# A change to a kernel

A Trainium2 kernel in raw Bass. Each change is traced through the code before it is run; then its result is given, and at the end why.

## The inputs

From the reference program:

~~~python
D_MODEL = 1024
BATCH = 1
SEQ = 256
DEPTH = 1
CHUNK = 64
Q_BLOCK = 128
MIX_WIDTH = D_MODEL
POOL_WIDTH = MIX_WIDTH // 2
POOL_WINDOWS = (2, 4, 8, 16)
POOL_GROUPS = len(POOL_WINDOWS)
POOL_GROUP_DIM = POOL_WIDTH // POOL_GROUPS
ATTN_WIDTH = MIX_WIDTH - POOL_WIDTH
DIFF_HEAD_DIM = 64
V_HEAD_DIM = 2 * DIFF_HEAD_DIM
N_DIFF_HEADS = ATTN_WIDTH // V_HEAD_DIM
IN_WIDTH = POOL_WIDTH + 3 * ATTN_WIDTH
D_FF = 2816
CONV_WIDTH = 3
ROPE_THETA = 10000.0
EPS = 1e-6
D_MIX = 2 * D_MODEL
SSD_WIDTH = D_MIX // 2
SSD_HEAD_DIM = 64
SSD_HEADS = SSD_WIDTH // SSD_HEAD_DIM
SSD_GROUPS = 2
SSD_STATE = 128
SSD_CONV = 4
SSD_XBC = SSD_WIDTH + 2 * SSD_GROUPS * SSD_STATE
ML_WIDTH = D_MIX - SSD_WIDTH
ML_HEADS = 8
ML_HEAD_DIM = ML_WIDTH // ML_HEADS
ML_CONV = 4
IN_COLS = (SSD_WIDTH + SSD_XBC + SSD_HEADS) + (4 * ML_WIDTH + 2 * ML_HEADS)
MOE_GROUPS = 4
EXPERTS_PER_GROUP = 8
N_EXPERTS = MOE_GROUPS * EXPERTS_PER_GROUP
TOP_K = 2
D_EXPERT = D_MODEL // 2
STAB_INIT = -1e30
def setup_inputs(seed=0):
    out = dict(first_inputs(seed))
    for name, value in second_inputs(seed + 1).items():
        if name != "x":
            out[name + "_2"] = value
    return out
def setup_inputs(seed=0):
    import zlib
    import numpy as np
    out = dict(_drawn_inputs(seed))
    spreads = {}
    factors = {'lambda_k2': 4.926,
     'conv_b': 2.695,
     'ml_conv_b_2': 3.43,
     'ml_i_bias_2': 64.0,
     'ml_norm_w_2': 12.517,
     'router_e_b_2': 24.151,
     'norm_f_w_2': 8.023,
     'lambda_q1': 3.803,
     'ssd_conv_b_2': 4.544,
     'ssd_norm_w_2': 4.34,
     'norm2_w_2': 3.085,
     'router_g_b_2': 5.183}
    for name, (base, spread) in spreads.items():
        noise = np.random.default_rng([zlib.crc32(name.encode()), seed]).standard_normal(out[name].shape)
        drawn = base * np.exp(spread * noise) if base else spread * noise
        out[name] = __import__('jax').numpy.asarray(drawn.astype(out[name].dtype))
    for name, factor in factors.items():
        out[name] = (out[name] * factor).astype(out[name].dtype)
    return out
~~~

## The kernel

This version passes the check below. Parts that the changes do not touch are left out, as marked.

~~~python
from contextlib import ExitStack
import numpy as np
import concourse.bass as bass
from concourse import mybir
P = 128
T = 2
S = 256
D = 1024
ALU = mybir.AluOpType
ACT = mybir.ActivationFunctionType
F32 = mybir.dt.float32
F32R = mybir.dt.float32r
# ... lines 13 to 19 left out
HL = 3
PC = 2048
NT = 5
NS = 128 * NT
# ... lines 24 to 61 left out
        for part in range(2):
# ... lines 63 to 88 left out
NSC = 64 ** -0.5
# ... lines 90 to 92 left out
def numbered(names):
    return {n: i + 1 for i, n in enumerate(names)}
COL = numbered([(s, j) for s in ("mix", "attn", "ffn", "n1", "ssd0", "ssd1", "ml0", "ml1")
                for j in range(4 if s in ("mix", "ffn", "n1") else 2)])
P_CUM = numbered(["sums", "turned", "max"])
V_CUM = numbered(["bias", "rows", "max", "nmx"])
# ... lines 99 to 107 stand in the diff
MLS = [4, 5, 4, 5, 4, 5, 4, 4]
MLY = [5, 4, 5, 4, 5, 4, 5, 5]
MIXB = [2, 3, 5, 7]
SPB = {1: 0, 2: 4}
GATB = [7, 0, 1, 2, 3, 4, 5, 6]
# ... lines 113 to 116 left out
X_COLS = numbered([(c, t) for c in range(2) for t in range(T)])
X_ADDS = numbered([(n, t) for n in ("wm0", "wm1", "we0", "we1") for t in range(T)])
FT0 = numbered([("up", g) for g in range(NG)] + [("xbc", c) for c in range(6)]
# ... lines 120 to 138 left out
PI = {n: i for i, n in enumerate(PIECES)}
# ... lines 140 to 166 left out
        self.sem, self.n = sem, 0
    def up(self):
        self.n += 1
        return self.sem
def bc(ap, *shape):
    return ap.broadcast_to(list(shape))
def build(nc, a, out):
    ctx = ExitStack()
    with ctx:
        def sb(name, *shape, dt=F32):
            return ctx.enter_context(nc.sbuf_tensor(name, [P, *shape], dt))
        def sem(name):
            return ctx.enter_context(nc.semaphore("s_" + name))
        raw = [sb(f"raw{i}", PC) for i in range(RAW)]
        WH = [sb(f"WH{i}", PC, dt=F32R) for i in range(HL)]
        WL = [sb(f"WL{i}", PC, dt=F32R) for i in range(HL)]
        HTH, HTL = sb("HTH", 8, S, dt=F32R), sb("HTL", 8, S, dt=F32R)
        MXH, MXL = sb("MXH", 8, S, dt=F32R), sb("MXL", 8, S, dt=F32R)
# ... lines 185 to 188 left out
        X = sb("X", T, D)
        H = sb("H", T, D)
        TMP = sb("TMP", 2, 512)
        CV = sb("CV", 4, S)
# ... lines 193 to 195 left out
        bank = [ctx.enter_context(nc.psum_tensor(f"bank{i}", [P, 512], F32)) for i in range(8)]
# ... lines 197 to 202 left out
        cvf = CV[:, :, :].rearrange("p a b -> p (a b)")
        def const(name, n, at=0):
            return cn[:, CN[name] + at:CN[name] + at + n]
# ... lines 206 to 216 left out
        ss, rs = small(2), small(2)
        posf = small(2)
        lm = small(6)
        mx, nm, sums, rc, cc, esq = small(4), small(8), small(16), small(2), small(2), small(8)
# ... lines 221 to 224 left out
        AV, ADT, LF = small(16), AL[:, :, 0:16], AL[:, :, 16:24]
        gss, grs = small(4), small(4)
        nmt, nmx, den = (small(16).rearrange("p (t h) -> p t h", t=T) for _ in range(3))
        vmean, dsq, va = (small(16).rearrange("p (g t h) -> p g t h", g=2, t=T) for _ in range(3))
# ... lines 229 to 234 stand in the diff
        ang, kk, kc = (XBCT[:, 0, 64 * i:64 * i + 64].rearrange("p (t f) -> p t f", t=T) for i in range(3))
        sin, cos = (XBCT[:, 1, 64 * i:64 * i + 64].rearrange("p (t f) -> p t f", t=T) for i in range(2))
        QKR = ZZ
        RT8 = XS.rearrange("p t (i s) -> p (t i) s", s=S)
# ... lines 239 to 241 left out
        mask = MXH[:, 4:6, :].rearrange("p a b -> p (a b)")
# ... lines 243 to 253 left out
        QKT = big(9216, 8, S)
        DD = [big(384 * i, 384) for i in range(2)]
        ST = [big(768 + 384 * i, 384) for i in range(2)]
        YM = XS
# ... lines 258 to 264 stand in the diff
            n = int(np.prod(shape))
            v = RB[:, rb_at[0]:rb_at[0] + n]
            rb_at[0] += n
# ... lines 268 to 273 stand in the diff
        topq, topi = rb(T, 32), rb(T, 1)
        rb_at[0] -= T * 33
        CR, OI = rb(4, 32), rb(2, 32)
        cnt, Gf = DTv.rearrange("p t c -> p (t c)"), G.rearrange("p t c -> p (t c)")
        t1, lim, pad, top, first = Gf[:, 0:32], Gf[:, 32:37], Gf[:, 37:41], Gf[:, 41:43], Gf[:, 43:44].bitcast(I32)
        FL, US, EQ, TB = rb(32, NT), rb(32 * NT), rb(32 * NT), rb(4)
        MM = el
        rank = CR[:, 2:4, :]
        off, inc = OI[:, 0, :], OI[:, 1, :]
        H2H, H2L = (v[:, :, :].rearrange("p (t a) b -> p t (a b)", t=T) for v in (MXH, MXL))
        def by_row(v):
# ... lines 285 to 290 stand in the diff
        YACC = [big(8 * NS + 512 * NT * i, NT, 512) for i in range(2)]
        GM, EQg = (v.rearrange("p (a b) -> p a b", a=NT) for v in (US, EQ))
        GMf = GM.rearrange("p a b -> p (a b)")
        XCH, XCL = ([v[:, 4 * i:4 * i + 4, :].rearrange("p a (b c) -> p (a b) c", c=128) for i in range(2)]
                    for v in (MXH, MXL))
        XC0 = [HTL[:, 4 * i:4 * i + 4, :].rearrange("p a (b c) -> p (a b) c", c=128) for i in range(2)]
        def xc_of(u):
            return XC0 if u == 0 else (XCH[u % 2], XCL[u % 2])
        hidden = HTH[:, 0:6, :].rearrange("p a b -> p (a b)").rearrange("p (i k c) -> p i k c", i=4, k=3)
        HIH, HIL = ([hidden[:, o + i] for i in range(2)] for o in (0, 2))
        SG = [cvf[:, i * 512:(i + 1) * 512] for i in range(2)]
        GU = [(0, 1), (2, 3)]
# ... lines 303 to 323 left out
        d_cn, d_cn2, d_pt, d_pos, d_br, d_pa, d_pw, d_gb, d_wsm, d_iota, d_wrt, d_gbf, d_out = (
            sem("d_" + n) for n in ("cn", "cn2", "pt", "pos", "br", "pa", "pw", "gb", "wsm", "iota", "wrt", "gbf",
                                    "out"))
        d_raw = [sem(f"d_raw{i}") for i in range(RAW)]
        p_used, p_cols, p_tok0, p_rt, p_score, p_pmean, p_pmix, p_prob, p_av, p_ft0, p_sp, p_spT, p_cb, p_xsT, p_cum = (
            sem("p_" + n) for n in ("used", "cols", "tok0", "rt", "score", "pmean", "pmix", "prob", "av", "ft0", "sp",
                                    "spT", "cb", "xsT", "cum"))
        p_xt, p_seg, p_y, p_mld, p_mls, p_mlT, p_mlv, p_route, p_gat, p_selT, p_hidT, p_back = (
            sem("p_" + n) for n in ("xt", "seg", "y", "mld", "mls", "mlT", "mlv", "route", "gat", "selT", "hidT", "back"))
        a_wh, a_sq, a_h1, a_mask, a_colh, a_rot, a_vcp, a_pcp, a_rtc, a_lam, a_ex, a_atc, a_pmc, a_pmh, a_osq, a_upi, a_sil, \
            a_uph = (sem("a_" + n) for n in ("wh", "sq", "h1", "mask", "colh", "rot", "vcp", "pcp", "rtc", "lam", "ex", "atc",
                                             "pmc", "pmh", "osq", "upi", "sil", "uph"))
# ... lines 336 to 346 stand in the diff
                                                  "gz", "gn", "cum", "mn", "sv", "gh", "xa"))
        v_xtl, v_route, v_sel, v_xst, v_gm, v_xc, v_gs, v_hid, v_hil, v_yg, v_yl, v_xg, v_fo = (
# ... lines 349 to 354 stand in the diff
                if i >= RAW:
                    e.wait_ge(p_used if is_mixed(i - RAW) else v_wl, i - RAW + 1)
                dst = raw[i % RAW][:, :].rearrange("p (k n) -> p k n", k=src.shape[1])
                e.dma_start(dst, src).then_inc(d_raw[i % RAW], 16)
# ... lines 359 to 363 left out
            for t in range(T):
                e.dma_start(X[:, t, :], a["x"][t * P:(t + 1) * P, :]).then_inc(d_x[t], 16)
# ... lines 366 to 385 left out
            e.dma_start(iota, a["iota"].partition_broadcast(P)).then_inc(d_iota, 16)
# ... lines 387 to 411 left out
            e.wait_ge(v_route, V_ROUTE["first"])
            load_unit(0)
            e.wait_ge(v_route, V_ROUTE["units"])
# ... lines 415 to 419 left out
            e.dma_start(out[0:P, :], X[:, 0, :]).then_inc(d_out, 16)
            e.wait_ge(a_fo, 1)
# ... lines 422 to 425 left out
        def scalar(e):
            own = Count(own_a)
            def split(i):
                if i >= HL:
                    e.wait_ge(p_used, i - HL + 1)
                e.wait_ge(d_raw[i % RAW], 16 * (i // RAW + 1))
                n = PC // 2 if is_mixed(i) else PC
                e.activation(WH[i % HL][:, 0:n], raw[i % RAW][:, 0:n], ACT.Copy).then_inc(a_wh, 1)
            def square(name, t, sem_x, x0):
                e.wait_ge(sem_x, x0)
                if SQ[name, t] > 1:
                    e.wait_ge(a_sq, SQ[name, t] - 1)
                e.activation(cvf, X[:, t, :], ACT.Square, accum_out=ss[:, t:t + 1]).then_inc(a_sq, 1)
# ... lines 439 to 444 left out
            def columns(name, gname, k0, banks, dh, part=None):
                for j, w in enumerate(banks):
# ... lines 447 to 449 left out
                    for i in range(2):
                        k = k0 + 2 * j + i
                        e.activation(dh[:, 2 * j + i, :], bank[w][:, i * 256:(i + 1) * 256], ACT.Copy,
                                     scale=ptcol(gname, k)).then_inc(a_colh, 1)
# ... lines 454 to 489 left out
            def soft(h):
                for n in range(2):
# ... lines 492 to 495 left out
                    for i, (c0, c1) in enumerate(HALF_C):
                        s = 4 * h + 2 * n + i
                        e.activation(sx[:, c0:c1], bank[w][:, c0:c1], ACT.Exp, bias=nm[:, m + i:m + i + 1],
                                     scale=NSC, accum_out=sums[:, s:s + 1]).then_inc(a_ex, 1)
# ... lines 500 to 505 left out
            def pool_hi(g):
                e.wait_ge(p_pmix, g + 1)
                e.activation(MXH[:, g, :], bank[MIXB[g]][:, 0:256], ACT.Copy,
                             scale=ptcol("pool_scale", g)).then_inc(a_pmh, 1)
# ... lines 510 to 575 left out
            def conv(kind, c, banks, between=None):
                cw, cb, n = (("ssd_conv_w_2", "ssd_conv_b_2", 12) if kind == "xbc"
                             else ("ml_conv_w_2", "ml_conv_b_2", 16))
                for f in range(2):
# ... lines 580 to 592 left out
                    e.activation(u, bank[banks[f]][:, 0:256], ACT.Identity, bias=ptcol(cb, j),
                                 scale=ptcol(cw, 3 * n + j)).then_inc(a_cvi, 1)
# ... lines 595 to 623 left out
            for t in range(T):
                for b in range(2):
                    e.wait_ge(p_xsT, 2 * t + b + 1)
                    e.activation(XS[:, t, b * 512:(b + 1) * 512], bank[4 + b][:, :], ACT.Copy).then_inc(a_xsc, 1)
            e.wait_ge(p_cb, 2)
            e.wait_ge(d_cn2, 16)
            e.activation(esel, cn[0:48, CN["esel"]:CN["esel"] + 24], ACT.Copy).then_inc(a_cum, 1)
            e.activation(ident_r, ident, ACT.Copy).then_inc(a_cum, 1)
            e.activation(neg_r, const("neg", 384), ACT.Copy).then_inc(a_cum, 1)
            e.wait_ge(p_cum, P_CUM["turned"])
            e.activation(rowsT, bank[1][0:48, 0:256], ACT.Copy).then_inc(a_cum, 1)
            z_job(1)
            def gated_squares(g):
                for t in range(T):
# ... lines 638 to 641 left out
                    e.activation(cvf[:, t * 512:(t + 1) * 512], XS[:, t, g * 512:(g + 1) * 512], ACT.Square,
                                 accum_out=gss[:, k:k + 1]).then_inc(a_gsq, 1)
            fill = [(n, kh) for n in ("v0", "v1", "o0", "o1") for kh in range(2)]
            for pair, (n, kh) in enumerate(fill):
# ... lines 646 to 650 left out
                for t in range(T if kh else 0):
                    evac(n, t, PI[n, 1])
                    if n[0] == "v":
                        for i in range(4):
                            m = e.activation(VV[:, t, (4 * c + i) * 128:(4 * c + i + 1) * 128],
                                             bank[6 + t][:, i * 128:(i + 1) * 128], ACT.Copy,
                                             accum_out=vmean[:, c, t, i:i + 1])
                        m.then_inc(a_vv, 1)
                    else:
                        e.activation(OG[:, t, c * 512:(c + 1) * 512], bank[6 + t][:, :], ACT.Copy).then_inc(a_og, 1)
# ... lines 661 to 674 left out
            def ml_turned(h):
# ... lines 676 to 678 left out
                e.activation(ST[h % 2], bank[MLY[h]][:, 0:384], ACT.Copy).then_inc(a_stc, 1)
            def value_squares(g):
                e.wait_ge(p_mlv, 4 * g + 4)
                for t in range(T):
                    e.activation(TMP[:, t, :], bank[2 * t + g][:, :], ACT.Square).then_inc(a_csq, 1)
# ... lines 684 to 687 left out
            for h in range(8):
# ... lines 689 to 697 left out
                elif h == 3:
                    e.wait_ge(a_og, 4)
                    e.activation(OG, OG, ACT.Tanh, scale=0.5).then_inc(a_ogt, 1)
                elif h == 4:
                    value_squares(0)
                elif h == 6:
                    columns("ml0", "ml_norm_w_2", 0, (0, 2), HTH[:, 0:4, :])
            value_squares(1)
            split(PI["wm1", 0] + 2)
            split(PI["wm1", 1] + 2)
            split(PI["we", 0, 0] + 2)
            columns("ml1", "ml_norm_w_2", 4, (0, 2), HTH[:, 4:8, :])
            split(PI["we", 1, 0] + 2)
            e.wait_ge(g_wr, 8)
            e.activation(wsh[:, 0:288], wr_norm, ACT.Copy).then_inc(a_whs, 1)
            def x_columns(c, t):
                k = X_COLS[c, t]
# ... lines 715 to 733 stand in the diff
            e.activation(dm, dm, ACT.Exp).then_inc(a_route, 1)
            split(NP)
            split(NP + 1)
            def gathered(k, half):
                e.wait_ge(p_gat, 8 * half + k + 1)
                e.activation(XST[k // 4][:, k % 4, half * (NS // 2):(half + 1) * (NS // 2)], bank[GATB[k]][:, 0:NS // 2],
                             ACT.Copy, scale=ptcol("norm2_by_row", k)).then_inc(a_xst, 1)
            for k in range(8):
                gathered(k, 0)
            e.wait_ge(a_xst, 8)
            for i in range(2):
                e.activation(XC0[0][:, 4 * i:4 * i + 4, :], XST[i][:, :, 0:128], ACT.Copy).then_inc(a_xch, 1)
# ... lines 746 to 748 left out
            e.wait_ge(v_route, V_ROUTE["units"])
            count = e.value_load(TBI[0:1, 3:4], min_val=0, max_val=UNITS)
            tile = {}
            def load_tile(u):
                tile[u] = e.value_load(TBI[u:u + 1, 1:2], min_val=0, max_val=NT - 1)
            def features(u):
                for i in range(2):
# ... lines 756 to 768 stand in the diff
                n = min(4, 2 * NT - 4 * j)
                e.wait_ge(p_selT, j + 1)
                e.activation(SELT[:, 2 * j:2 * j + n // 2, :].rearrange("p a b -> p (a b)"),
                             bank[SELB[j]][:, 0:128 * n], ACT.Copy).then_inc(a_selT, 1)
            def turn_hidden(u):
                e.wait_ge(p_hidT, u + 1)
# ... lines 775 to 787 stand in the diff
                    split(i + 1)
                turn_hidden(u - 1)
                split(i + 2)
                split(i + 3)
# ... lines 792 to 798 stand in the diff
                i = unit_base(u + 1)
                split(i)
                turn_hidden(u)
                split(i + 1)
                e.activation(sel_last.unsqueeze(1), SELT[:, bass.ds(tile[u], 1), :], ACT.Copy).then_inc(a_selL, 1)
                e.wait_ge(v_yg, 2 * u)
                for n, (j, hf) in enumerate(EARLY):
                    e.activation(back_parts(u, n)[0], YACC[hf][:, j, :], ACT.Copy).then_inc(a_yh, 1)
                e.wait_ge(p_used, i + 2)
                for n, (j, hf) in enumerate(LATE, 8):
                    y = YACC[hf][:, j, :] if j < NT else bank[GU[(u + 1) % 2][hf]][:, :]
                    e.activation(back_parts(u, n)[0], y, ACT.Copy).then_inc(a_yh, 1)
# ... lines 811 to 823 left out
            e.activation(cvf, X[:, 0, :], ACT.Square, accum_out=ss[:, 0:1]).then_inc(a_sq, 1)
            for hf in range(2):
                e.wait_ge(v_xadd, 11 + hf)
                e.activation(SG[hf], X[:, 1, hf * 512:(hf + 1) * 512], ACT.Square,
                             accum_out=(ss, rs)[hf][:, 1:2]).then_inc(a_sq, 1)
            e.wait_ge(v_xg, 2)
            e.wait_ge(g_rstd, RSTD["out", 1])
            e.activation(TMP[:, 0, :], TMP[:, 0, :], ACT.Copy, scale=rs[:, 1:2]).then_inc(a_fo, 1)
        def vector(e):
            own = Count(own_v)
            def split(i):
# ... lines 835 to 837 left out
                e.tensor_tensor(l, r, h.bitcast(F32), ALU.subtract).then_inc(v_wl, 1)
            def mean_eps(dst, src, n):
                return e.tensor_scalar(dst, src, 1.0 / n, EPS, ALU.mult, ALU.add)
            def means(name):
                for t in range(T):
                    e.wait_ge(a_sq, SQ[name, t])
                    mean_eps(rs[:, t:t + 1], ss[:, t:t + 1], D).then_inc(v_ms, 1)
            def row0(name):
                means(name)
                e.wait_ge(g_rstd, RSTD[name, 0])
                e.tensor_scalar(H[:, 0, :], X[:, 0, :], rs[:, 0:1], None, ALU.mult).then_inc(v_h0, 1)
            def columns(name, gname, k0, banks, dh, dl, part=None):
                for j, w in enumerate(banks):
# ... lines 851 to 858 left out
                    m.then_inc(v_coll, 1)
            def evac(name, t, piece):
                if t == 0:
                    e.wait_ge(p_tok0, TOK0[name])
                else:
                    e.wait_ge(p_used, piece + 1)
# ... lines 865 to 871 left out
            e.tensor_tensor(WL[0][:, 0:PC // 2], raw[0][:, 0:PC // 2], WH[0][:, 0:PC // 2].bitcast(F32),
                            ALU.subtract).then_inc(v_w0, 1)
            e.wait_ge(a_wh, 1)
            e.tensor_tensor(WL[0][:, PC // 2:PC], raw[0][:, PC // 2:PC], WH[0][:, PC // 2:PC].bitcast(F32),
                            ALU.subtract).then_inc(v_wl, 1)
# ... lines 877 to 909 left out
            def rope(c, t):
# ... lines 911 to 1149 left out
            for pair in range(8):
# ... lines 1151 to 1163 left out
                if pair == 1:
# ... lines 1165 to 1168 left out
                    e.tensor_tensor(nmt, nmx, CS[:, :, 16:24], ALU.subtract).then_inc(v_cum, 1)
# ... lines 1170 to 1187 left out
            def x_add(name, t, w, c, piece):
                xv = X[:, t, c * 512:(c + 1) * 512]
                evac(name, t, piece)
                e.tensor_tensor(xv, bank[w][:, :], xv, ALU.add).then_inc(v_xa, 1)
            def head_scales(g):
# ... lines 1193 to 1212 left out
                e.scalar_tensor_tensor(out=va[:, g], in0=va[:, g], scalar=4.0 / 128, in1=dsq[:, g], op0=ALU.mult,
                                       op1=ALU.add).then_inc(v_ms, 1)
            def scale_heads(g):
                e.wait_ge(g_rstd, RSTD[f"ml{g}"])
                for t in range(T):
                    yv = heads4(YM, t, g)
                    e.tensor_tensor(yv, yv, bc(va[:, g, t, :].unsqueeze(2), P, 4, 128), ALU.mult).then_inc(v_gh, 1)
# ... lines 1220 to 1238 left out
            split(PI["wm1", 1] + 2)
            scale_heads(1)
            for t in range(T):
                x_add("wm1", t, 6 + t, 1, PI["wm1", 1])
            split(PI["we", 0, 0] + 2)
            columns("ml1", "ml_norm_w_2", 4, (0, 2), HTH[:, 4:8, :], HTL[:, 4:8, :])
            split(PI["we", 1, 0] + 2)
            e.wait_ge(a_whs, 2)
            e.tensor_tensor(wsl[:, 0:288], wr_norm, wsh[:, 0:288].bitcast(F32), ALU.subtract).then_inc(v_wsl, 1)
            def x_columns(c, t):
                e.wait_ge(a_xth, X_COLS[c, t])
                h, l = (v[:, :, t * 128:(t + 1) * 128] for v in xcols[c])
# ... lines 1251 to 1268 stand in the diff
                e.scalar_tensor_tensor(out=L[:, t, :], in0=bank[5][:, t * 64:t * 64 + 36], scalar=rs[:, t:t + 1],
                                       in1=brow("router_g_b_2", 36), op0=ALU.mult, op1=ALU.add).then_inc(own.up(), 1)
            def bt(v, n):
# ... lines 1272 to 1278 stand in the diff
                after()
                e.tensor_tensor(eq, vals, bt(mval, n), ALU.is_ge).then_inc(own.up(), 1)
                after()
                e.scalar_tensor_tensor(out=eq, in0=eq, scalar=-100.0, in1=bc(iot.unsqueeze(1), P, T, n),
                                       op0=ALU.mult, op1=ALU.add).then_inc(own.up(), 1)
# ... lines 1284 to 1299 stand in the diff
                                   op1=ALU.add).then_inc(own.up(), 1)
            top1(el, 32, const("iota", 32, 4), m2_, oh2)
# ... lines 1302 to 1312 stand in the diff
            e.tensor_tensor(cnt, CR[:, 0, :], CR[:, 1, :], ALU.add).then_inc(own.up(), 1)
            after()
            e.scalar_tensor_tensor(out=t1, in0=cnt, scalar=0.0, in1=const("desc", 32), op0=ALU.is_gt,
                                   op1=ALU.mult).then_inc(own.up(), 1)
# ... lines 1317 to 1321 left out
            e.tensor_scalar(first, top[:, 0:1], -1.0, 32.0, ALU.mult, ALU.add).then_inc(v_route, 1)
            e.tensor_tensor(off, inc, cnt, ALU.subtract).then_inc(own.up(), 1)
# ... lines 1324 to 1336 left out
            e.scalar_tensor_tensor(out=pad, in0=lim[:, 0:NT - 1], scalar=128.0, in1=lim[:, 1:NT], op0=ALU.add,
                                   op1=ALU.subtract).then_inc(own.up(), 1)
# ... lines 1339 to 1343 left out
            e.tensor_tensor(shift, shift, bc(pad.unsqueeze(1), P, 32, NT - 1), ALU.mult).then_inc(own.up(), 1)
# ... lines 1345 to 1349 left out
            e.tensor_tensor(rank, rank, bc(off.unsqueeze(1), P, T, 32), ALU.add).then_inc(own.up(), 1)
            for ohx, px in ((oh1, pos), (oh2, pos2)):
                after()
                e.tensor_tensor(MM, ohx, rank, ALU.mult).then_inc(own.up(), 1)
                after()
                e.reduce_sum(px, MM, AX).then_inc(own.up(), 1)
            e.wait_ge(d_iota, 16)
            for half in range(2):
                hs = slice(half * (NS // 2), (half + 1) * (NS // 2))
                for t in range(T):
                    after()
                    e.tensor_scalar(SEL[:, t, hs], iota[:, hs], pos[:, t:t + 1], None, ALU.is_equal).then_inc(own.up(), 1)
                for t in range(T):
# ... lines 1363 to 1369 stand in the diff
            FLf = FL.rearrange("p a b -> p (a b)")
            EQ4 = EQ.rearrange("p (a b) -> p a b", a=32)
            e.tensor_tensor(FL, o4, lo, ALU.max).then_inc(own.up(), 1)
            e.wait_ge(own.sem, own.n - 1)
            e.tensor_tensor(EQ4, i4, hi, ALU.min).then_inc(own.up(), 1)
            after()
            e.tensor_tensor(FL, EQ4, FL, ALU.is_gt).then_inc(own.up(), 1)
            after()
            e.tensor_tensor_scan(US, bc(ones[:, 0:1], P, 32 * NT), FLf, 0.0, ALU.mult, ALU.add).then_inc(own.up(), 1)
            after()
            e.scalar_tensor_tensor(out=EQ, in0=US, scalar=const("up1", 1), in1=FLf, op0=ALU.is_equal,
                                   op1=ALU.mult).then_inc(own.up(), 1)
            e.tensor_copy(TB[:, 3:4], US[:, 32 * NT - 1:32 * NT]).then_inc(own.up(), 1)
            for i, code_name in enumerate(("ecode", "tcode")):
                after()
                e.tensor_tensor(FLf, EQ, const(code_name, 32 * NT), ALU.mult).then_inc(own.up(), 1)
# ... lines 1386 to 1391 left out
            e.tensor_copy(TBI, TB).then_inc(v_route, 1)
            split(NP)
            e.wait_ge(a_xch, 2)
# ... lines 1395 to 1398 left out
            def gathered(k):
                e.wait_ge(p_gat, 8 + k + 1)
                e.tensor_scalar(XST[k // 4][:, k % 4, NS // 2:NS], bank[GATB[k]][:, 0:NS // 2], ptcol("norm2_by_row", k),
# ... lines 1402 to 1407 left out
            e.wait_ge(a_route, A_ROUTE["dm"])
            e.reduce_sum(gsum, ge2, AX).then_inc(own.up(), 1)
            e.tensor_scalar(g1, dm, 1.0, None, ALU.add).then_inc(own.up(), 1)
            after()
            e.tensor_tensor(g1, g1, gsum, ALU.mult).then_inc(own.up(), 1)
# ... lines 1413 to 1424 stand in the diff
            sl = bc(const("slot", NT).unsqueeze(2), P, NT, 32)
# ... lines 1426 to 1433 stand in the diff
            e.tensor_tensor(GM, GM, EQg, ALU.mult).then_inc(own.up(), 1)
            after()
            e.wait_ge(v_route, V_ROUTE["units"])
# ... lines 1437 to 1441 left out
            def gate_column(u):
                e.tensor_copy(gs[u % 2], GMf[:, bass.ds(code[u], 1)]).then_inc(v_gs, 1)
            def gate_hidden(u):
                e.wait_ge(p_used, unit_base(u) + 4)
                e.wait_ge(a_sg, u + 1)
# ... lines 1447 to 1449 left out
            def features_low(u):
                e.wait_ge(a_xch, 2 * u + 2)
# ... lines 1452 to 1468 left out
            def gather_y(u):
                for hf in range(2):
# ... lines 1471 to 1473 left out
                    e.tensor_tensor(yv, bank[YB[hf]][:, :].unsqueeze(1), yv, ALU.add).then_inc(v_yg, 1)
            def turn_hidden(u):
                e.wait_ge(a_tmpc, u + 1)
                if u > 1:
                    e.wait_ge(p_used, unit_base(u))
                e.tensor_tensor(HIL[u % 2], bank[TBK][:, 0:384].rearrange("p (k c) -> p k c", k=3),
                                HIH[u % 2].bitcast(F32), ALU.subtract).then_inc(v_hil, 1)
            def unit(u):
# ... lines 1482 to 1492 left out
                if u > 1:
                    e.wait_ge(p_used, unit_base(u - 1) + 6)
# ... lines 1495 to 1500 left out
            def last_unit(u):
# ... lines 1502 to 1504 left out
                e.wait_ge(p_used, unit_base(u) + 6)
                gather_y(u - 1)
                split(i + 1)
                for n, (j, hf) in enumerate(EARLY):
                    h, l = back_parts(u, n)
                    e.wait_ge(a_yh, n + 1)
                    e.tensor_tensor(l, YACC[hf][:, j, :], h.bitcast(F32), ALU.subtract).then_inc(v_yl, 1)
                for n, (j, hf) in enumerate(LATE, 8):
                    y = YACC[hf][:, j, :] if j < NT else bank[GU[(u + 1) % 2][hf]][:, :]
                    h, l = back_parts(u, n)
                    e.wait_ge(a_yh, n + 1)
                    e.tensor_tensor(l, y, h.bitcast(F32), ALU.subtract).then_inc(v_yl, 1)
# ... lines 1517 to 1595 left out
        def tensor(e):
# ... lines 1597 to 1600 left out
            def warm(n, w):
                for _ in range(n):
                    e.matmul(bank[w][:, 0:128], ident, ident, start=True, stop=True)
# ... lines 1604 to 1627 left out
            def tok_half(lh, ll, i, kh, banks, free=(), tok0=False, cols=None, ready=None, between=None):
                wh, wl = piece(i, 4)
# ... lines 1630 to 1646 left out
            def feature_tiles(i, banks, c, free, half, between=None, cols=None):
                wh, wl = piece(i, 8)
# ... lines 1649 to 1756 left out
            for g in range(NG + 1):
# ... lines 1758 to 1763 left out
                if g:
                    wh, wl = piece(PI["down", g - 1], 2)
                    for f in range(2):
                        j, s = 2 * (g - 1) + f, 2 * ((g - 1) % 2) + f
                        e.wait_ge(v_mxl, j + 1)
                        for t in range(T):
                            for hf in range(2):
                                ts, hs = slice(t * 128, (t + 1) * 128), slice(hf * 512, (hf + 1) * 512)
# ... lines 1772 to 1917 left out
            e.wait_ge(v_coll, COL["ssd1", 1])
            for h in range(8):
# ... lines 1920 to 1922 left out
                else:
                    k = CVT["mk", 3, 0]
                    tok_half(MXH, MXL, PI["wm0", h - 6], h - 6, (6, 7), () if h > 6 else ((v_cvt, k), (v_cvt, k + 1)),
# ... lines 1926 to 1929 left out
            tok_half(MXH, MXL, PI["wm1", 0], 0, (6, 7), ((v_xa, 1), (v_xa, 2)), between=lambda: ml_v(7))
            tok_half(MXH, MXL, PI["wm1", 1], 1, (6, 7), tok0=True)
            e.wait_ge(v_coll, COL["ml0", 1])
            tok_half(HTH, HTL, PI["we", 0, 0], 0, (4, 5), ((v_sv, 8), (a_stc, 8)))
            tok_half(HTH, HTL, PI["we", 1, 0], 0, (6, 7), ((v_xa, 3), (v_xa, 4)))
            columns(YM[:, :, 512:1024], (0, 2), ((v_gh, 3), (v_gh, 4)), ((v_coll, COL["ml0", 0]), (v_coll, COL["ml0", 1])))
            e.wait_ge(v_coll, COL["ml1", 1])
# ... lines 1937 to 1957 stand in the diff
            bw, MMf = bank[6], MM.rearrange("p t e -> p (t e)")
# ... lines 1959 to 1989 stand in the diff
                        tau, t = 2 * j + i // 2, i % 2
                        m = e.transpose(bank[w][:, i * 128:(i + 1) * 128],
                                        SEL[:, t, tau * 128:(tau + 1) * 128].bitcast(F32), ident)
                    m.then_inc(p_selT, 1)
            def turn_hidden(u):
# ... lines 1995 to 1997 left out
                for k in range(4):
                    m = e.transpose(bank[TBK][:, k * 128:(k + 1) * 128], SG[u % 2][:, k:512:4], ident)
                m.then_inc(p_hidT, 1)
            def down(u, i, banks=YB):
                e.wait_ge(v_hil, u + 1)
                for k in range(3):
                    if k % 2 == 0:
                        wh, wl = piece(i + k // 2, 2)
                    for hf in range(2):
                        hs = slice(hf * 512, (hf + 1) * 512)
                        if k == 0 and banks == YB:
                            e.wait_ge(*((v_yg, 2 * u - 1 + hf) if u else (a_selT, 3)))
                        m = three(bank[banks[hf]][:, :], HIH[u % 2][:, k, :], HIL[u % 2][:, k, :], wh[:, k % 2, hs],
                                  wl[:, k % 2, hs], k == 0, False)
                    if k == 1:
                        m.then_inc(p_used, 1)
# ... lines 2014 to 2017 left out
                m.then_inc(p_used, 1)
            def unit(u):
# ... lines 2020 to 2024 left out
                for b in range(2):
                    if u > 1 and b == 0:
                        e.wait_ge(a_sg, u - 1)
# ... lines 2028 to 2031 left out
                    elif u == 0:
                        gate_matrix()
                        e.wait_ge(a_xst, 10)
                    for kh in range(2):
                        wh, wl = piece(i, 4)
# ... lines 2037 to 2039 left out
                        m.then_inc(p_used, 1)
# ... lines 2041 to 2045 left out
            e.wait_ge(v_route, V_ROUTE["units"])
# ... lines 2047 to 2055 left out
            def last_unit(u):
# ... lines 2057 to 2059 left out
                e.wait_ge(a_selL, 1)
# ... lines 2061 to 2117 left out
~~~

## The check

Each version is built for the chip and then run in the instruction-level simulator with its race detector on. The run must end, and the outputs must be finite and agree with the reference within bounds. A version can fail by a data race, a semaphore race, a deadlock, NaN or inf, wrong values, a read of memory that it has not written, or a refusal by the build. The simulator fills memory that was never written with NaN and refuses most reads of bytes that still belong to an earlier tile. The race detector takes semaphore waits and drains, with what follows from them, as order. Queue order serves between TensorE's matmuls and transposes, except in the row-tile case below; on another engine it does not order a compute instruction's write after an earlier compute instruction's read, whatever the distance. It also counts as data races, when nothing orders them, two engines on one PSUM bank and 32-partition quadrant, reads included; two matmuls from different row tiles of one tiling mode into one bank and quadrant; and two Pool instructions in which different Q7 cores both read or both write the same 16 partitions, the cores being counted from each operand's start partition. A wait on an engine's compute instruction covers its earlier compute instructions. Most reads of SBUF or PSUM bytes last written under another tensor's name are refused, padding included.

## Change 1, to the kernel above

~~~diff
--- before.py
+++ after.py
@@ -99,9 +99,10 @@
 A_CUM = numbered(["sel", "ident", "neg", "rows"])
 RSTD = numbered([(s, t) for s in ("mix", "attn", "ffn", "fin", "n1") for t in range(T)]
                 + ["ssd0", "ssd1", "ml0", "ml1"] + [(s, t) for s in ("n2", "out") for t in range(T)])
-SQ = numbered([(s, t) for s in ("mix", "ffn", "fin", "n1", "n2") for t in range(T)] + [("out", i) for i in range(3)])
-V_ROUTE = numbered(["ge2", "mm", "dm", "h2l", "first", "units", "gates"])
-A_ROUTE = numbered(["h2h", "ge2", "dm"])
+SQ = numbered([(s, t) for s in ("mix", "ffn", "fin", "n1") for t in range(T)]
+              + [("n2", c, t) for c in range(2) for t in range(T)] + [("out", i) for i in range(3)])
+V_ROUTE = numbered(["ge2", "mm", "dm", "first", "units", "gates"])
+A_ROUTE = numbered(["ge2", "dm"])
 P_ROUTE = numbered(["counts", "gates"])
 HROW = numbered(["ffn", "n1"])
 TOK0 = numbered(["q", "k", "v", "p", "z0", "z1", "v0", "v1", "o0", "o1", "wm0", "wm1", "we0", "we1"])
@@ -229,6 +230,7 @@
         TBI = small(4).bitcast(I32)
         gs = [small(1) for _ in range(2)]
         IG = G[:, :, 16:24]
+        ssh, rsu, rsS = gss[:, 0:2], [grs[:, i:i + 1] for i in range(2)], vmean.rearrange("p g t h -> p (g t h)")[:, 0:NT]
         ZZ, XBCT, XS, VV = big(0, T, D), big(2048, 12, S), big(5120, T, D), big(7168, T, D)
         pool_a = BIG[:, 9216:10752]
         pool_w = BIG[:, 10752:11264].rearrange("p (g c) -> p g c", g=4)
@@ -258,7 +260,8 @@
         gbf = H[:, 0, :]
         iota = big(10240, NS)
         wr_raw, wr_norm = big(4096, 288), big(4384, 288)
-        xcols = [[v[:, o:o + 4, :] for v in vs] for vs, o in (((MXH, MXL), 4), ((HTH, HTL), 0))]
+        xcols = [[v[PI["we", 1, 0] % HL][:, 0:4 * S].rearrange("p (k s) -> p k s", k=4) for v in (WH, WL)],
+                 [v[:, 0:4, :] for v in (HTH, HTL)]]
         RB = H[:, 1, :]
         rb_at = [0]
         def rb(*shape):
@@ -268,6 +271,7 @@
             assert rb_at[0] <= 1024
             return v.rearrange("p (a b) -> p a b", a=shape[0]) if len(shape) == 2 else v
         L = rb(T, 36)
+        GX = L.rearrange("p t c -> p (t c)")[:, 0:33 * T].rearrange("p (t c) -> p t c", t=T)
         goh, ge2 = rb(T, 4), rb(T, 4)
         oh1, oh2, el = rb(T, 32), rb(T, 32), rb(T, 32)
         gmx, gsum, m1_, m2_, dm, g1, g2, pos, pos2 = (rb(2) for _ in range(9))
@@ -285,6 +289,9 @@
             return v.rearrange("q (p k) -> q k p", k=8)
         def in_rows(v):
             return v.rearrange("q (k p) -> q k p", k=8)
+        def row_halves(v, t, c):
+            ps = slice(c * 64, (c + 1) * 64)
+            return by_row(X[:, t, :])[:, :, ps], in_rows(v[:, t, :])[:, :, ps]
         SEL = HTH[:, 0:NT, :].rearrange("p a b -> p (a b)").rearrange("p (t s) -> p t s", t=T)
         SELT = HTL[:, 0:NT, :]
         XST = [big(4 * NS * i, 4, NS) for i in range(2)]
@@ -336,11 +343,11 @@
         a_cvi, a_cvs, a_cth, a_whs, a_sptv, a_ln, a_aexp, a_zs, a_xsc, a_sege, a_vv, a_og, a_gsq, a_emx, a_stc, a_ogt, \
             a_nexp, a_csq, a_cum = (sem("a_" + n) for n in ("cvi", "cvs", "cth", "whs", "sptv", "ln", "aexp", "zs", "xsc",
                                                      "sege", "vv", "og", "gsq", "emx", "stc", "ogt", "nexp", "csq", "cum"))
-        a_xth, a_route, a_xst, a_selT, a_xch, a_sg, a_hih, a_tmpc, a_yh, a_selL, a_fo = (
-            sem("a_" + n) for n in ("xth", "route", "xst", "selT", "xch", "sg", "hih", "tmpc", "yh", "selL", "fo"))
-        v_wl, v_ms, v_h0, v_coll, v_ang, v_ropm, v_rope, v_lam, v_nm, v_rec, v_sm, v_pml, v_ors, v_on, \
+        a_xth, a_route, a_xst, a_selT, a_xch, a_sg, a_tmpc, a_yh, a_selL, a_fo = (
+            sem("a_" + n) for n in ("xth", "route", "xst", "selT", "xch", "sg", "tmpc", "yh", "selL", "fo"))
+        v_wl, v_ms, v_h0, v_coll, v_ang, v_ropm, v_rope, v_lam, v_nm, v_sm, v_pml, v_ors, v_on, \
             v_xadd, v_upg, v_upt, v_upm, v_mxl, v_fx = (
-                sem("v_" + n) for n in ("wl", "ms", "h0", "coll", "ang", "ropm", "rope", "lam", "nm", "rec",
+                sem("v_" + n) for n in ("wl", "ms", "h0", "coll", "ang", "ropm", "rope", "lam", "nm",
                                         "sm", "pml", "ors", "on", "xadd", "upg", "upt", "upm", "mxl", "fx"))
         v_cvt, v_qk, v_wsl, v_gv, v_lem, v_lf, v_adt, v_cbv, v_xd, v_ww, v_gz, v_gn, v_cum, v_mn, v_sv, \
             v_gh, v_xa = (sem("v_" + n) for n in ("cvt", "qk", "wsl", "gv", "lem", "lf", "adt", "cbv", "xd", "ww",
@@ -349,6 +356,7 @@
             sem("v_" + n) for n in ("xtl", "route", "sel", "xst", "gm", "xc", "gs", "hid", "hil", "yg", "yl", "xg", "fo"))
         g_rstd, g_xsd, g_vm, g_vc, g_wr, g_yz = (sem("g_" + n) for n in ("rstd", "xsd", "vm", "vc", "wr", "yz"))
         own_v, own_a = (sem("own_" + n) for n in "va")
+        a_rh, v_rl, a_rsu = sem("a_rh"), sem("v_rl"), sem("a_rsu")
         a_w0, v_w0 = sem("a_w0"), sem("v_w0")
         def sync(e):
             def load_piece(i, src):
@@ -715,19 +723,28 @@
                 e.wait_ge(p_xt, k)
                 e.activation(xcols[c][0][:, :, t * 128:(t + 1) * 128],
                              bank[2 * c + t][:, :].rearrange("p (k s) -> p k s", k=4), ACT.Copy).then_inc(a_xth, 1)
+            def half_squares(c, t):
+                e.wait_ge(v_xa, X_ADDS[f"we{c}", t])
+                e.wait_ge(a_sq, SQ["n2", c, t] - 1)
+                e.activation(cvf[:, 0:512], X[:, t, c * 512:(c + 1) * 512], ACT.Square,
+                             accum_out=(ssh, ss)[c][:, t:t + 1]).then_inc(a_sq, 1)
+            def rows_high(c, t):
+                x, h = row_halves(H2H, t, c)
+                e.activation(h, x, ACT.Copy).then_inc(a_rh, 1)
+            e.wait_ge(p_used, PI["wm1", 1] + 1)
+            for t in range(T):
+                half_squares(0, t)
+                rows_high(0, t)
             x_columns(0, 0)
             x_columns(0, 1)
-            for t in range(T):
-                x_columns(1, t)
-                e.wait_ge(v_xa, X_ADDS["we1", t])
-                e.wait_ge(a_sq, SQ["n2", t] - 1)
-                e.activation(cvf, X[:, t, :], ACT.Square, accum_out=ss[:, t:t + 1]).then_inc(a_sq, 1)
+            half_squares(1, 0)
+            x_columns(1, 0)
+            x_columns(1, 1)
+            half_squares(1, 1)
+            rows_high(1, 0)
+            rows_high(1, 1)
             e.wait_ge(p_sp, 2)
             e.activation(TMP[0:36, 1, 0:256], bank[4][0:36, 0:256], ACT.Copy).then_inc(a_sptv, 1)
-            for t in range(T):
-                e.wait_ge(g_rstd, RSTD["n2", t])
-                m = e.activation(in_rows(H2H[:, t, :]), by_row(X[:, t, :]), ACT.Copy, scale=rs[:, t:t + 1])
-            m.then_inc(a_route, 1)
             e.wait_ge(v_route, V_ROUTE["ge2"])
             e.activation(ge2, ge2, ACT.Exp).then_inc(a_route, 1)
             e.wait_ge(v_route, V_ROUTE["dm"])
@@ -756,13 +773,17 @@
                     xs4 = XST[i].rearrange("p k (t c) -> p k t c", t=NT)
                     e.activation(XCH[u % 2][:, 4 * i:4 * i + 4, :].unsqueeze(2), xs4[:, :, bass.ds(tile[u], 1), :],
                                  ACT.Copy).then_inc(a_xch, 1)
+            def norm_column(u):
+                e.activation(rsu[u % 2], rsS[:, bass.ds(tile[u], 1)], ACT.Copy).then_inc(a_rsu, 1)
             load_tile(1)
             e.wait_ge(v_xst, 4)
             e.wait_ge(a_xst, 12)
             features(1)
             split(NP + 3)
             e.wait_ge(p_used, NP + 2)
-            e.activation(SG[0], bank[GU[0][0]][:, :], ACT.Silu).then_inc(a_sg, 1)
+            e.wait_ge(v_gm, 2)
+            e.activation(SG[0], bank[GU[0][0]][:, :], ACT.Silu, scale=rsS[:, 0:1]).then_inc(a_sg, 1)
+            norm_column(1)
             split(NP + 4)
             split(NP + 5)
             for j in range(3):
@@ -775,13 +796,14 @@
                 if u > 1:
                     e.wait_ge(p_used, unit_base(u))
                 e.activation(HIH[u % 2], bank[TBK][:, 0:384].rearrange("p (k c) -> p k c", k=3),
-                             ACT.Copy).then_inc(a_hih, 1)
+                             ACT.Copy)
                 e.activation(TMP[:, u % 2, 0:128], bank[TBK][:, 384:512], ACT.Copy).then_inc(a_tmpc, 1)
             def unit(u):
                 if u > 1:
                     load_tile(u)
                     e.wait_ge(p_used, unit_base(u - 2) + 4)
                     features(u)
+                    norm_column(u)
                 i = unit_base(u)
                 if u > 1:
                     split(i)
@@ -792,7 +814,8 @@
                 e.wait_ge(p_used, i + 2)
                 if u > 1:
                     e.wait_ge(p_hidT, u - 1)
-                e.activation(SG[u % 2], bank[GU[u % 2][0]][:, :], ACT.Silu).then_inc(a_sg, 1)
+                e.wait_ge(a_rsu, u)
+                e.activation(SG[u % 2], bank[GU[u % 2][0]][:, :], ACT.Silu, scale=rsu[u % 2]).then_inc(a_sg, 1)
                 split(i + 4)
                 split(i + 5)
             def last_unit(u):
@@ -1251,18 +1274,26 @@
                 e.tensor_tensor(l, bank[2 * c + t][:, :].rearrange("p (k s) -> p k s", k=4), h.bitcast(F32),
                                 ALU.subtract).then_inc(v_xtl, 1)
             def row_mean(t):
-                e.wait_ge(a_sq, SQ["n2", t])
+                e.wait_ge(a_sq, SQ["n2", 1, t])
+                e.tensor_tensor(ss[:, t:t + 1], ss[:, t:t + 1], ssh[:, t:t + 1], ALU.add).then_inc(own.up(), 1)
+                e.wait_ge(own.sem, own.n)
                 mean_eps(rs[:, t:t + 1], ss[:, t:t + 1], D).then_inc(v_ms, 1)
+            def rows_low(c, t):
+                e.wait_ge(a_rh, 2 * c + t + 1)
+                (x, h), (_, l) = row_halves(H2H, t, c), row_halves(H2L, t, c)
+                e.tensor_tensor(l, x, h.bitcast(F32), ALU.subtract).then_inc(v_rl, 1)
             for t in range(T):
                 x_add("we0", t, 4 + t, 0, PI["we", 0, 1])
+                rows_low(0, t)
             for t in range(T):
                 x_columns(0, t)
             x_add("we1", 0, 6, 1, PI["we", 1, 1])
+            x_add("we1", 1, 7, 1, PI["we", 1, 1])
             x_columns(1, 0)
-            x_add("we1", 1, 7, 1, PI["we", 1, 1])
             row_mean(0)
             x_columns(1, 1)
             row_mean(1)
+            rows_low(1, 0)
             e.wait_ge(p_spT, 2)
             for t in range(T):
                 e.wait_ge(g_rstd, RSTD["n2", t])
@@ -1272,7 +1303,7 @@
                 return bc(v.unsqueeze(2), P, T, n)
             def after():
                 e.wait_ge(own.sem, own.n)
-            def top1(vals, n, iot, mval, onehot):
+            def first_largest(vals, n, iot, mval):
                 eq, idx = (topq, topi) if n == 32 else (topq[:, :, 0:n], topi)
                 after()
                 e.reduce_max(mval, vals, AX).then_inc(own.up(), 1)
@@ -1284,16 +1315,20 @@
                 after()
                 e.tensor_reduce(idx[:, :, 0], eq, AX, ALU.min).then_inc(own.up(), 1)
                 after()
+                return eq, idx
+            def top1(vals, n, iot, mval, onehot):
+                eq, idx = first_largest(vals, n, iot, mval)
                 e.tensor_tensor(onehot, eq, bt(idx[:, :, 0], n), ALU.is_equal).then_inc(own.up(), 1)
-            top1(L[:, :, 0:4], 4, const("iota", 4), gmx, goh)
-            e.tensor_tensor(ge2, L[:, :, 0:4], bt(gmx, 4), ALU.subtract).then_inc(v_route, 1)
-            after()
-            e.tensor_scalar(goh, goh, 1.0, 1e30, ALU.subtract, ALU.mult).then_inc(own.up(), 1)
-            after()
-            for t in range(T):
+            eq, idx = first_largest(L[:, :, 0:4], 4, const("iota", 4), gmx)
+            for t in range(T):
+                e.tensor_scalar(goh[:, t, :], eq[:, t, :], idx[:, t, :], -1e30, ALU.subtract,
+                                ALU.mult).then_inc(own.up(), 1)
+            for t in range(T):
+                e.wait_ge(own.sem, own.n - 1)
                 e.tensor_tensor(el[:, t, :].rearrange("p (g c) -> p g c", g=4),
                                 L[:, t, 4:36].rearrange("p (g c) -> p g c", g=4),
                                 bc(goh[:, t, :].unsqueeze(2), P, 4, 8), ALU.add).then_inc(own.up(), 1)
+            e.tensor_tensor(ge2, L[:, :, 0:4], bt(gmx, 4), ALU.subtract).then_inc(v_route, 1)
             top1(el, 32, const("iota", 32, 4), m1_, oh1)
             after()
             e.scalar_tensor_tensor(out=el, in0=oh1, scalar=-2e30, in1=el, op0=ALU.mult,
@@ -1302,11 +1337,7 @@
             after()
             e.tensor_tensor(MM, oh1, oh2, ALU.add).then_inc(v_route, 1)
             e.tensor_tensor(dm, m2_, m1_, ALU.subtract).then_inc(v_route, 1)
-            e.wait_ge(a_route, A_ROUTE["h2h"])
-            for t in range(T):
-                m = e.scalar_tensor_tensor(out=in_rows(H2L[:, t, :]), in0=by_row(X[:, t, :]), scalar=rs[:, t:t + 1],
-                                           in1=in_rows(H2H[:, t, :].bitcast(F32)), op0=ALU.mult, op1=ALU.subtract)
-            m.then_inc(v_route, 1)
+            rows_low(1, 1)
             e.wait_ge(p_route, P_ROUTE["counts"])
             e.tensor_copy(CR, bank[6][:, 0:128].rearrange("p (a b) -> p a b", a=4)).then_inc(own.up(), 1)
             after()
@@ -1363,7 +1394,10 @@
                     e.wait_ge(own.sem, own.n - 1 + t)
                     m = e.scalar_tensor_tensor(out=SEL[:, t, hs], in0=iota[:, hs], scalar=pos2[:, t:t + 1],
                                                in1=SEL[:, t, hs].bitcast(F32), op0=ALU.is_equal, op1=ALU.add)
-                m.then_inc(v_sel, 1)
+                    if half == 0:
+                        m.then_inc(v_sel, 1)
+                if half:
+                    m.then_inc(v_sel, 1)
             e.tensor_tensor(inc, off, cnt, ALU.add).then_inc(own.up(), 1)
             o4, i4 = (bc(v.unsqueeze(2), P, 32, NT) for v in (off, inc))
             lo, hi = (bc(const(n, NT).unsqueeze(1), P, 32, NT) for n in ("lo", "hi"))
@@ -1413,12 +1447,15 @@
             after()
             e.reciprocal(g1, g1).then_inc(own.up(), 1)
             after()
+            e.tensor_tensor(g1, g1, rs, ALU.mult).then_inc(own.up(), 1)
+            e.tensor_copy(GX[:, :, 32:33], rs.unsqueeze(2)).then_inc(own.up(), 1)
+            e.wait_ge(own.sem, own.n - 1)
             e.tensor_tensor(g2, g1, dm, ALU.mult).then_inc(own.up(), 1)
             e.tensor_tensor(oh1, oh1, bt(g1, 32), ALU.mult).then_inc(own.up(), 1)
             e.wait_ge(own.sem, own.n - 1)
             e.tensor_tensor(oh2, oh2, bt(g2, 32), ALU.mult).then_inc(own.up(), 1)
             after()
-            e.tensor_tensor(oh1, oh1, oh2, ALU.add).then_inc(v_route, 1)
+            e.tensor_tensor(GX[:, :, 0:32], oh1, oh2, ALU.add).then_inc(v_route, 1)
             split(NP + 2)
             split(NP + 3)
             og, ig = (bc(v.unsqueeze(1), P, NT, 32) for v in (off, inc))
@@ -1426,8 +1463,9 @@
             e.tensor_tensor(EQg, og, sl, ALU.is_le).then_inc(own.up(), 1)
             after()
             e.wait_ge(p_route, P_ROUTE["gates"])
-            e.tensor_tensor(GM, bank[6][:, 0:32 * NT].rearrange("p (a b) -> p a b", a=NT), EQg,
-                            ALU.mult).then_inc(v_gm, 1)
+            bg = bank[6][:, 0:33 * NT].rearrange("p (a b) -> p a b", a=NT)
+            e.tensor_tensor(GM, bg[:, :, 0:32], EQg, ALU.mult).then_inc(v_gm, 1)
+            e.tensor_copy(rsS, bg[:, :, 32]).then_inc(v_gm, 1)
             e.wait_ge(v_gm, 1)
             e.tensor_tensor(EQg, ig, sl, ALU.is_gt).then_inc(own.up(), 1)
             after()
@@ -1937,21 +1975,23 @@
             def turn_x(c, t):
                 e.wait_ge(v_xa, X_ADDS[f"we{c}", t])
                 transpose4(2 * c + t, X[:, t, c * 512:(c + 1) * 512]).then_inc(p_xt, 1)
-            def logits(c):
+            def logits(c, end):
                 wh, wl = (v[:, 0:288].rearrange("p (k n) -> p k n", k=8) for v in (wsh, wsl))
                 xh, xl = xcols[c]
                 e.wait_ge(v_wsl, 2)
                 e.wait_ge(v_xtl, X_COLS[c, 1])
-                for i in range(4):
+                for i in range(end - 2 if c == 0 else 0, end):
                     m = three(bank[4][0:36, 0:256], wh[:, 4 * c + i, :], wl[:, 4 * c + i, :], xh[:, i, :], xl[:, i, :],
                               c == 0 and i == 0, c == 1 and i == 3)
                 return m
             tok_half(HTH, HTL, PI["we", 0, 1], 1, (4, 5), tok0=True)
             tok_half(HTH, HTL, PI["we", 1, 1], 1, (6, 7), tok0=True, between=lambda: [turn_x(0, t) for t in range(T)])
             turn_x(1, 0)
-            logits(0)
+            logits(0, 2)
             turn_x(1, 1)
-            logits(1).then_inc(p_sp, 1)
+            logits(0, 4)
+            warm(2, 0)
+            logits(1, 4).then_inc(p_sp, 1)
             small_turn(36, 2)
             warm(20, 0)
             e.wait_ge(v_route, V_ROUTE["mm"])
@@ -1959,31 +1999,35 @@
             e.matmul(bw[:, 0:64], ones, MMf, start=True, stop=True)
             e.matmul(bw[:, 64:128], tri, MMf, start=True, stop=True).then_inc(p_route, 1)
             warm(36, 0)
-            for half in range(2):
-                e.wait_ge(v_sel, half + 1)
-                hs = slice(half * (NS // 2), (half + 1) * (NS // 2))
+            e.wait_ge(v_rl, 4)
+            for t in range(T):
+                e.wait_ge(v_sel, t + 1)
                 for k in range(8):
-                    if half == 0 and k == 0:
-                        e.wait_ge(v_route, V_ROUTE["h2l"])
-                    if half:
-                        e.wait_ge(a_xst, k + 1)
-                    for t in range(T):
-                        for i, part in enumerate((H2H, H2L)):
-                            m = e.matmul(bank[GATB[k]][:, 0:NS // 2], part[:, t, k * 128:(k + 1) * 128], SEL[:, t, hs],
-                                         start=(t == 0 and i == 0), stop=(t == 1 and i == 1))
-                    m.then_inc(p_gat, 1)
+                    for i, part in enumerate((H2H, H2L)):
+                        m = e.matmul(bank[GATB[k]][:, 0:NS // 2], part[:, t, k * 128:(k + 1) * 128],
+                                     SEL[:, t, 0:NS // 2], start=(t == 0 and i == 0), stop=(t == 1 and i == 1))
+                    if t:
+                        m.then_inc(p_gat, 1)
+            e.wait_ge(v_sel, 3)
+            for k in range(8):
+                e.wait_ge(a_xst, k + 1)
+                for t in range(T):
+                    for i, part in enumerate((H2H, H2L)):
+                        m = e.matmul(bank[GATB[k]][:, 0:NS // 2], part[:, t, k * 128:(k + 1) * 128],
+                                     SEL[:, t, NS // 2:NS], start=(t == 0 and i == 0), stop=(t == 1 and i == 1))
+                m.then_inc(p_gat, 1)
             def gate_matrix():
                 e.wait_ge(v_route, V_ROUTE["gates"])
                 e.wait_ge(v_xst, 4)
-                bg = bank[6][:, 0:32 * NT].rearrange("p (a b) -> p a b", a=NT)
+                bg = bank[6][:, 0:33 * NT].rearrange("p (a b) -> p a b", a=NT)
                 for j in range(NT):
                     for t in range(T):
-                        m = e.matmul(bg[:, j, :], SEL[:, t, j * 128:(j + 1) * 128].bitcast(F32), oh1[:, t, :],
+                        m = e.matmul(bg[:, j, :], SEL[:, t, j * 128:(j + 1) * 128].bitcast(F32), GX[:, t, :],
                                      start=(t == 0), stop=(t == 1))
                 m.then_inc(p_route, 1)
             def turn_selection():
                 e.wait_ge(a_xst, 12)
-                e.wait_ge(v_gm, 1)
+                e.wait_ge(v_gm, 2)
                 for j in range(3):
                     w, n = SELB[j], min(4, 2 * NT - 4 * j)
                     for i in range(n):
~~~

### Trace

1. Hunks in order.
- SQ splits n2 into four counts. V_ROUTE drops h2l and A_ROUTE drops h2h.
- New views: ssh on gss, rsu on grs, rsS on vmean, GX on L.
- xcols[0] moves from MXH/MXL to a WH/WL slot, and row_halves is added.
- a_hih and v_rec go; a_rh, v_rl and a_rsu arrive.
- Scalar gets half squares, raw-row highs, norm_column and scaled Silu.
- Vector gets summed means, rows_low, shorter group masking, three v_sel increments, and gates times rs with a 33rd column.
- Tensor splits logits(0), adds `warm(2, 0)`, reorders the first gather half, and makes bank 6 gates 33 wide.

2. xcols[0]. `split(PI["wm1", 1] + 2)`, `split(PI["we", 0, 0] + 2)` and `split(PI["we", 1, 0] + 2)` fit the piece order wm1.1=a-1, we00=a, we10=a+1, we01=a+2, we11=a+3, NP=a+4. The PIECES list itself is left out. The slot is (a+1)%3, and 4*256=1024 columns fit in 2048. Is it still being read when x_columns(0,0) writes it? Scalar waits for p_xt 1, which the tensor queue issues inside we11, after the we10 matmuls. MATMULs complete in program order, as the Trainium skill's TensorE page says. Vector waits for a_xth. The next owner is NP: both its splits follow the dm routing, which follows p_spT, hence every logits matmul. No overlap.

3. H2H in MXH. rows_high(0,0) follows `e.wait_ge(p_used, PI["wm1", 1] + 1)`, the last MXH matmul. rows_low(0,0) follows x_add we0, whose evac waits for p_tok0, later than wm1. For c=0, X columns 0..511 become p=0..63 over k=8, 512 elements, and both sides of the copy have shape [128,8,64]. Counts of a_rh are (0,0)=1, (0,1)=2, (1,0)=3, (1,1)=4, matching `2 * c + t + 1`. Every rows_high reads an X half whose v_xa was awaited by half_squares just before it.

4. half_squares. It writes cvf[:, 0:512] and ssh for c=0, ss for c=1. Could gated_squares' earlier cvf write or the vector's read of gss still be open? The v_xa wait for we0 is on vector work after the ssd means, which had to consume those sums. The lines of those means are left out, but their results feed the scaled branch ahead. Successive half squares are spaced by `SQ["n2", c, t] - 1`, and the issue order is 00, 01, 10, 11, like SQ. row_mean adds ssh to ss and waits `own.n` before reading. One v_ms increment per t remains for the rstd work.

5. Cycle check of the new order.
- Vector: add(we0,0), low(0,0) needs a_rh 1; add(we0,1), low(0,1) needs a_rh 2; scalar supplies each after the matching v_xa.
- Scalar x_columns(0,*) needs p_xt 1 and 2. Vector x_columns(0,1) gives v_xtl 2, which opens logits(0,2).
- Vector then adds we1 for both t, needing only the we11 matmuls.
- Scalar half(1,0), then x_columns(1,0) and (1,1) with p_xt 3 and 4. Tensor's turn_x(1,1) needs v_xa and the earlier v_xtl 2.
- row_mean(0) needs a_sq of (1,0), already issued. Vector x_columns(1,1) has its a_xth, then row_mean(1) has (1,1). rows_low(1,0) has a_rh 3. No cycle appears.

6. logits. Call (0,2) runs i=0,1; (0,4) runs 2,3; (1,4) runs 0..3. Start is at the first only and stop at the last. `warm(2, 0)` writes bank 0 while the bank 4 group is open: another bank, so other written bits. Bank 0 readers were scalar and vector x_columns(0,0), covered by v_xtl 2, since vector itself waited for a_xth.

7. Group masking. eq holds iota-100*is_ge and idx its minimum, so (eq-idx)*-1e30 is 0 for the chosen group and at most about 1e32 in size elsewhere: finite. With N increments after both goh writes, t=0 waits N-1; its own increment makes N+1, so t=1 waits N. Each goh is complete. ge2 is still the first v_route increment, then MM=2, dm=3, first=4, units=5, gates=6. a_route is ge2=1, dm=2. topq is rewritten only after `after()`.

8. SEL and gather. v_sel reaches 1 and 2 for t=0,1 of the first half, then 3. Tensor waits for 1, 2, 3. Eight groups stay open at once, but in eight different banks. p_gat rises only at t=1, giving 1..8, then 9..16, the values scalar and vector await. Bank 6's counts: can the t=0 pass overwrite them early? v_sel 1 comes after the CR copy. Banks 2 and 3 were read by x_columns, before p_sp; bank 5 by L on vector. `v_rl` 4 covers all highs and lows.

9. Gates. GX is 66 of L's 72 columns. L's last reads, el and ge2, precede many own waits. `own.n - 1` after the rs copy covers g1*rs; the next one covers g2. The GX sum comes last and increments gates, covering the column-32 copy too. The product g1*rs carries the norm for the up factor, while Silu's scale carries it for the gate: the algebra matches the earlier normalised rows. bg is 165 columns, one bank. Empty slots give scale 0 and Silu 0.

10. v_gm 2 before unit 0's Silu. Vector needs split(NP+3), which scalar issued before its wait, and the gate matmuls, which need only v_xst 4 and the gates. Tensor needs no later scalar piece to get there. Turn_selection's wait for 2 also protects the bank 6 read by the rsS copy.

11. rsu. norm_column(1) makes a_rsu 1, unit 2 makes 2; Silu of u waits for u. Does norm_column(3) overwrite rsu[1] before unit 1's Silu has read it? Queue order does not settle that on scalar. In unit 2, turn_hidden(1) waits for p_hidT 2; that transpose takes SG[1] after gate_hidden(1), which waited for a_sg 2. So the read has ended; the same holds for u-2 in general. For u=2, slot 0 had no Silu reader. The wait between SG[1] and its transpose is in left-out lines.

12. Removed increments. HIH's copy loses a_hih, but the next scalar copy increments a_tmpc, which the vector awaits; a wait on a compute instruction covers that engine's earlier compute instructions. No printed line names a_hih or v_rec.

13. The riskiest new access is norm_column's rewrite of rsu under an earlier Silu, closed by `e.wait_ge(p_hidT, u + 1)` in the preceding unit's turn_hidden. Next is xcols[0] in a live weight slot, closed by p_xt and p_spT. No fault was found; the forecast is a pass.

Verdict before the run: it passes the check (chance of passing: 85 in 100).

### Result

The version passed the check. It also gave the right result on a Trainium2 chip.

## Why change 1 passed

A near version failed with a data race:

~~~text
PsumBankConflict: PSUM bank conflict (core 0): PE WRITE(bank6) and the earlier DVE READ(bank6) both use PSUM bank 6, partitions 0-31, and nothing orders them: the earlier instruction is DVE instruction #727 and engine PE is only synchronized with DVE instructions through #726.
Prior Instruction I-7075 : DVE TensorCopy out=[dt.float32@sm_set+350:[[416, 128], [1, 5]]] in=[dt.float32@bank6_set+32:[[512, 128], [33, 5]]]  update:S[s_v_gm]++1
[cut]
~~~

From that version to this one:

~~~diff
--- before.py
+++ after.py
@@ -2028,5 +2028,5 @@
             def turn_selection():
                 e.wait_ge(a_xst, 12)
-                e.wait_ge(v_gm, 1)
+                e.wait_ge(v_gm, 2)
                 for j in range(3):
                     w, n = SELB[j], min(4, 2 * NT - 4 * j)
~~~

The easiest place to break is bank 6 after the gate matmuls. Change 1 adds a second VectorE read of it: after the `GM` multiply, `e.tensor_copy(rsS, bg[:, :, 32]).then_inc(v_gm, 1)`. TensorE next transposes the selection into the `SELB` banks. With the change, `turn_selection` has `e.wait_ge(v_gm, 2)`, so both reads have completed before the first transpose.

The near version leaves `e.wait_ge(v_gm, 1)` there. That count is met by the multiply alone. Its message names the DVE TensorCopy that reads `bank6` from element 32 with pattern `[33, 5]`, the 33rd column of each of five groups, and raises `s_v_gm`. PE is synchronized only through #726 and the copy is #727; #726 is likely the multiply. `SELB` is not printed, but the message shows a PE write to bank 6.

The deciding rule, in the message and in the Trainium skill's PSUM page: two engines must not touch one bank and quadrant unordered, reads included. Before the change `GM` was the only such read raising `v_gm`, so 1 was enough.

`e.wait_ge(v_gm, 2)` before the first Silu orders ScalarE's read of `rsS`. It does not hold TensorE's transposes behind that copy. What the near version would do on a chip is not run.

The trace in hindsight. The forecast was right. Step 10 decided it: "Turn_selection's wait for 2 also protects the bank 6 read by the rsS copy" is exactly what the near version loses. Step 13 names the `rsu` rewrite as riskiest instead; its closure through `p_hidT` stands. Recounted: `GX` takes 66 of 72 columns, the gates 165 of 512, and `v_gm` rises twice.

Step 2 rests on a piece order whose list is left out, step 4 partly on the unprinted ssd means, step 11 on an unprinted wait between `SG` and its transpose. Step 10 takes bank 6 as one of the `SELB` banks, which is not printed; the message confirms it. The pass settles, for the simulated orders, the weight-slot reuse and the `gss` reuse.

To carry over. When a change adds a second read of a PSUM bank on another engine after the one that raised the semaphore, check that TensorE's wait before rewriting that bank counts the new read too, not only that the new value's consumer waits for it.
